# A change to a kernel

A Trainium2 kernel in Tile. Each change is traced through the code before it is run; then its result is given, and at the end why.

## The inputs

From the reference program:

~~~python
D_MODEL = 1024
BATCH = 1
SEQ = 1024
DEPTH = 1
DEC_BATCH = 1
DEC_SEQ = 32
PAST_LEN = 512
CHUNK = 64
D_A = D_MODEL
CONV_A_WIDTH = 31
D_INNER = 2 * D_MODEL
SSM_HEAD_DIM = 64
SSM_HEADS = D_INNER // SSM_HEAD_DIM
SSM_GROUPS = 4
SSM_STATE = 128
CONV_B_WIDTH = 4
D_XBC = D_INNER + 2 * SSM_GROUPS * SSM_STATE
PLE_DIM = 256
IN_SIZES = (D_A, D_A, D_A, D_INNER, D_XBC, SSM_HEADS, D_MODEL, D_MODEL, D_MODEL)
D_IN_TOTAL = sum(IN_SIZES)
DEEPNORM_ALPHA = (2 * DEPTH) ** 0.25
DEEPNORM_BETA = (8 * DEPTH) ** -0.25
LN_EPS = 1e-5
kernel_name = "conformer_mamba2_gated_stream_step"
_first_inputs = setup_inputs
_narrow_inputs = setup_inputs
~~~

The reference program's inputs, by name, type and shape:

~~~text
x_prompt: float32 [1, 1024, 1024]
x_sample: float32 [1, 32, 1024]
cache_conv_a: float32 [1, 1, 30, 1024]
cache_conv_b: float32 [1, 1, 3, 3072]
state_ssm: float32 [1, 1, 32, 64, 128]
p_prompt: float32 [1, 1, 1024, 256]
p_sample: float32 [1, 1, 32, 256]
w_in: float32 [1, 1024, 11296]
b_in: float32 [1, 11296]
conv_a_w: float32 [1, 31, 1024]
conv_a_b: float32 [1, 1024]
norm_a_g: float32 [1, 1024]
norm_a_b: float32 [1, 1024]
w_a_out: float32 [1, 1024, 1024]
conv_b_w: float32 [1, 4, 3072]
conv_b_b: float32 [1, 3072]
dt_bias: float32 [1, 32]
a_log: float32 [1, 32]
d_skip: float32 [1, 32]
gnorm_w: float32 [1, 2048]
w_b_out: float32 [1, 2048, 1024]
w_out: float32 [1, 1024, 1024]
w_ple: float32 [1, 256, 1024]
ln_g: float32 [1, 1024]
ln_b: float32 [1, 1024]
~~~

## The kernel

This version passes the check below. Parts that the changes do not touch are left out, as marked.

~~~python
from collections import deque, defaultdict
import numpy as np
import concourse.bacc as bacc
import concourse.bass as bass
import concourse.tile as tile
from concourse import mybir
from concourse.bass_utils import run_bass_kernel_spmd
F32 = mybir.dt.float32
F32R = mybir.dt.float32r
AF = mybir.ActivationFunctionType
ALU = mybir.AluOpType
P = 128
TP, TS = 1024, 32
NT = TP + TS
GN = NT // 3
GR = [(g * GN, (g + 1) * GN) for g in range(3)]
D = 1024
EPS = 1e-5
ALPHA = 2.0 ** 0.25
KA, KB = 31, 4
LA, LB = KA - 1, KB - 1
WA, WB = NT + LA, NT + LB
O_VAL, O_GLU, O_GATE, O_Z, O_X = 0, 1024, 2048, 3072, 5120
O_B, O_C, O_DT, O_GA, O_GB, O_GP = 7168, 7680, 8192, 8224, 9248, 10272
GATE_OFF = (O_GATE, O_GP, O_GA, O_GB)
G_GATE, G_GA, G_GB = 0, 16, 24
NH = NT // 2
HN = NH // 2
def pair_tiles():
    gate = lambda n: ("gate", n, GATE_OFF[n // 8] + 128 * (n % 8))
# ... lines 31 to 43 stand in the diff
C_BIN = 0
C_CAW = C_BIN + len(TILES)
C_CAB = C_CAW + 8 * KA
# ... lines 47 to 52 left out
C_LNG = C_GNW + 16
C_LNB = C_LNG + 8
C_DT = C_LNB + 8
# ... lines 56 to 63 stand in the diff
        self.free, self.tag, self.stored = [], {}, {}
    def add(self, pool, names, at=0.0):
        self.free.extend((at, pool, n) for n in names)
# ... lines 67 to 80 left out
def emit(nc, tc, I, O, ctx):
    cpool = ctx.enter_context(tc.tile_pool(name="const", bufs=1))
    tpool = ctx.enter_context(tc.tile_pool(name="t", bufs=1))
    dpool = ctx.enter_context(tc.tile_pool(name="scr", bufs=1, space=bass.MemoryType.DRAM))
    cur = [0]
    T, U = Units(cur), Units(cur)
    T.add(tpool, [f"t{i}" for i in range(22)])
    U.add(tpool, [f"u{i}" for i in range(7)])
    guards = [tc.tile_pool(name="x4", bufs=1), tc.tile_pool(name="pw", bufs=1, side="right")]
    xpool, ppw = (g.__enter__() for g in guards)
    psguard = [tc.tile_pool(name="ps0", bufs=1, space=bass.MemoryType.PSUM)]
# ... lines 92 to 96 left out
    def new_psum(name):
        psguard[0].__exit__(None, None, None)
        psguard[0] = tc.tile_pool(name=name, bufs=1, space=bass.MemoryType.PSUM, reuse_waits="tile")
        pspool[0] = psguard[0].__enter__()
    def tget(shape=(P, NT), dtype=F32, name="t"):
        old = lambda x: min(f[0] for f in x.free) if x.free else 1e9
        first = len(T.free) > 0 if cur[0] < S_CL + 12 else old(T) <= old(U)
        return (T if first else U).get(list(shape), dtype, name)
    def tput(*ts):
        for t in ts:
            (T if id(t) in T.tag else U).put(t)
# ... lines 108 to 113 left out
    def tt(out, a, b, op):
        dve[0] += 144 + 1.053 * width(out)
        nc.vector.tensor_tensor(out, a, b, op)
    def stt(out, a, s, b, op0, op1):
        dve[0] += 200 + 1.053 * width(out)
        nc.vector.scalar_tensor_tensor(out, a, s, b, op0, op1)
    def tsc(out, a, s1, s2, op0, op1=None):
# ... lines 121 to 125 left out
    def act(out, a, f=AF.Copy, **kw):
        nc.scalar.activation(out, a, f, **kw)
    def load(dst, src):
        nc.sync.dma_start(dst, src)
    def store(dst, src, *tiles):
        (nc.sync if cur[0] < S_CL else nc.gpsimd).dma_start(dst, src)
        for x in (T, U):
            x.stored.update((id(t), cur[0]) for t in tiles)
        tput(*tiles)
    def mm(out, l, r, start=True, stop=True, more=False):
        nc.tensor.matmul(out, l, r, start=start, stop=stop, skip_group_check=more)
# ... lines 137 to 144 left out
    small = cpool.tile([P, 64], F32, name="small")
# ... lines 146 to 156 left out
    d_gate = dpool.tile([32, P, NT], F32, name="d_gate")
    d_ple = dpool.tile([8, P, NT], F32, name="d_ple")
    d_row = dpool.tile([12, NT], F32, name="d_row")
# ... lines 160 to 165 stand in the diff
    d_expa = dpool.tile([32, NT], F32, name="d_expa")
# ... lines 167 to 173 stand in the diff
        todo[(s, stage)].append((fn, a))
    def run(s, stage):
        lst = todo.pop((s, stage), [])
        for fn, a in lst:
            fn(*a)
    def run_fill(limit):
        while fill and dve[0] < limit:
            it = fill.popleft()
# ... lines 182 to 187 stand in the diff
        if S_WO <= s < S_WO + 2:
            src = d_wo[s - S_WO]
        if src is not None:
            t = wpool.tile([P, 1024], F32, tag="wraw", name=f"wraw{s}", bufs=2)
            load(t, src)
            wraw[s] = t
    def w_split(s):
# ... lines 195 to 197 left out
        hi = wpool.tile([P, 1024], F32R, tag="whi", name=f"whi{s}", bufs=2)
        act(hi, raw)
        lo = wpool.tile([P, 1024], F32R, tag="wlo", name=f"wlo{s}", bufs=2)
        tt(lo, raw, hi[:, :].bitcast(F32), ALU.subtract)
        wsplit[s] = (hi, lo)
    def three(ps, wh, wl, xh, xl, first, last, more=False):
# ... lines 204 to 212 left out
    def slot(s, nm, nk, rhs, evac):
        dve[0] = 0.0
        run(s, "ld0")
        w_load(s + 2)
        run(s, "ld")
        run(s, "st")
        run(s, "d0")
        w_split(s + 1)
        run(s, "a0")
        run(s, "d1")
        ws = wsplit.pop(s)
        if isinstance(ws, list):
            W = lambda q, i: ws[i // 4][q][:, i % 4 * P:i % 4 * P + P]
        else:
            W = lambda q, i: ws[q][:, i * P:i * P + P]
        spread = todo.pop((s, "dx"), [])
        n = 0
        for mi in range(nm):
            for g, (c0, c1) in enumerate(GR):
                ps = psum(bank())
                for k in range(nk):
                    xh, xl = rhs[k]
                    i = mi * nk + k
                    three(ps[:, :GN], W(0, i), W(1, i), xh[:, c0:c1], xl[:, c0:c1], k == 0, k == nk - 1)
                evac(mi, g, ps[:, :GN])
                for fn, a in spread[len(spread) * n // (3 * nm):len(spread) * (n + 1) // (3 * nm)]:
                    fn(*a)
                n += 1
                if n == nm:
                    run(s, "a1")
                elif n == 2 * nm:
                    run(s, "pm")
                    run(s, "a2")
        run(s, "d2")
        run_fill(14200.0 if ("pe", s) in busy else 11000.0)
        run(s, "pe")
        run(s, "end")
    def rows_pe(src):
        ps = psum(5)
        for g, (c0, c1) in enumerate(GR):
            mm(ps[32 * g:32 * g + 32, :GN], ones[:, :32], src[:, c0:c1])
        return ps
    def rows_copy(ps, dst, scale=1.0):
        for g, (c0, c1) in enumerate(GR):
# ... lines 257 to 264 left out
    def rstd_chain(get_v, scale, s, done):
        q = {}
        i = rows[0]
        rows[0] += 2
        o = 11 * 3 * (i // 2 % 2)
        sm = lambda k: root_t[:96, o + RC * k:o + RC * k + RC]
        def stats():
            q["v"] = get_v()
            q["ps"] = rows_pe(q["v"])
        def row():
            rows_copy(q["ps"], q["v"])
        def root():
            act(sm(1), sm(0), AF.Sqrt, bias=epsb[:96], scale=scale)
            tsc(sm(0), sm(0), scale, EPS, ALU.mult, ALU.add)
            nc.vector.reciprocal(sm(1), sm(1))
            newton(sm(1), sm(0), sm(2))
        def move_row():
            store(d_row[i:i + 1, :], q["v"][0:1, :])
            load(sm(0), d_row[i].rearrange("(p c) -> p c", p=96))
            tput(q["v"])
        def move_root():
            store(d_row[i + 1].rearrange("(p c) -> p c", p=96), sm(1))
            done(i + 1)
        at(s + 1, "pm", stats)
        at(s + 1, "a2", row)
        at(s + 1, "end", move_row)
        at(s + 2, "a1", root)
        at(s + 2, "end", move_root)
    H = 32
    X = [(T.get([P, NT], F32R, f"x{k}h"), T.get([P, NT], F32R, f"x{k}l")) for k in range(8)]
    TX = {}
    def tx_get(n, shape=(P, 4, NH)):
        return tuple(xpool.tile(list(shape), F32R, tag=f"{n}{q}", name=f"{n}{q}_{len(shape)}_{shape[1]}", bufs=1) for q in "hl")
# ... lines 298 to 300 left out
    RTAG = {"r11": 1, "r12": 1, "r22": 1, "s1": 1, "s2": 2, "s3": 1}
    def raw_tile(tag, name):
        return ppw.tile([P, 512], F32, tag=tag, name=name, bufs=RTAG[tag])
    def split_tile(j, name):
        return tuple(ppw.tile([P, 512], F32R, tag=f"o{j}{q}", name=f"{name}{q}", bufs=1) for q in "hl")
    def wq_load(i):
        wq.append([raw_tile(("r12", "s1", "r22", "s2")[i], f"wq{i}")])
        load(wq[i][0], I["wp"][i])
    def wq_split(i):
# ... lines 310 to 314 left out
    def p_split(k, g):
        c0, c1 = GR[g]
# ... lines 317 to 319 left out
    for g, (c0, c1) in enumerate(GR):
# ... lines 321 to 323 left out
    R = {}
    def r_quad(i, j):
        R[i, j] = []
        for q in range(2):
            u = tget((P, 2, NH), F32, "xraw")
            k = 4 * i + 2 * q
            load(u, I["xT"][k * P:(k + 2) * P, NH * j:NH * j + NH].rearrange("(k p) c -> p k c", p=P))
            R[i, j].append(u)
# ... lines 332 to 340 stand in the diff
    load(par, I["par"])
# ... lines 342 to 349 stand in the diff
        return I["w1"][2 * i + (q[0] == "2"), :, 512 * (q[1] == "2"):512 * (q[1] == "2") + 512]
# ... lines 351 to 357 stand in the diff
    def pw_hi(i, j, n):
        if i < len(PAIRS):
            pw[i, j] = split_tile(j, f"w{i}_{j}")
            act(pw[i, j][0], pr[i, n])
    def pw_lo(i, j, n):
# ... lines 363 to 403 left out
        src, dst = xq[n]
# ... lines 405 to 414 left out
    def x_sum(n, q):
        r11, r12, r21, r22 = (R[i][q] if i in R else None for i in ((0, 0), (0, 1), (1, 0), (1, 1)))
        if n == "D1":
            tt(r11, r11, r12, ALU.subtract)
        elif n == "T3":
            tt(r12, r22, r12, ALU.subtract)
        elif n == "N2":
            stt(r22, r22, -1.0, r11, ALU.mult, ALU.subtract)
        else:
            stt(r21, r22, -1.0, r21, ALU.mult, ALU.subtract)
    def x_put(i):
        tput(*R.pop(i))
    banks = [3, 4, 5, 6, 7]
    pls = {}
    def ple_group(m, g):
        c0, c1 = GR[g]
        ps = psum(bank())
        wh, wl = wq[m // 2]
# ... lines 433 to 474 stand in the diff
    def dt2():
        e, t, z2, q = dtt["e"][:, :NQ], dtt["t"][:, :NQ], dtt["t"][:, NQ:2 * NQ], dtt["t"][:, 2 * NQ:3 * NQ]
        tsc(t, e, -1.0, 2.0, ALU.mult, ALU.add)
# ... lines 478 to 487 left out
    def dt3():
        p96, z2, cum = (tget((P, NT), F32, n) for n in ("p96", "dts", "dtc"))
        dtt.update(p96=p96, z2=z2, cum=cum)
# ... lines 491 to 497 left out
    def dt4():
# ... lines 499 to 540 left out
    def dt8b():
# ... lines 542 to 544 left out
    def dt8c():
        load(decb[:, :, :], d_dec[:, :].partition_broadcast(P))
    def dt9():
        p96 = dtt["p96"]
        dtt["ps"] = []
        both = psum("A", (P, 2, 512))
        for half, (a, b) in enumerate(((0, 5), (5, 9))):
# ... lines 552 to 556 left out
            dtt["ps"].append(ps)
        drop("p96")
    def dt10():
        for ps, (a, b) in zip(dtt["ps"], ((0, 5), (5, 9))):
            n = min(b, 8) - a
# ... lines 562 to 576 stand in the diff
    wq_split(0)
    for g in range(3):
        for k in range(2):
            p_split(k, g)
    wq_split(1)
# ... lines 582 to 608 stand in the diff
    for q in range(2):
        t_split("t3", (0, 1), q)
    x_put((0, 1))
    pw_hi(0, 4, "s3")
    pw_lo(0, 4, "s3")
    pw_load(1, "s3")
# ... lines 615 to 621 stand in the diff
        return [[(lambda ps, f=lambda u: u: ps[:, :, :HN], t[:, NH * h_:NH * h_ + NH].rearrange("p (g c) -> p g c", g=2))]
                for h_ in range(2)]
    def padded(t, off, tail):
        a = off + NH
        return [[(lambda ps: ps[:, :, :HN], t[:, off:a].rearrange("p (g c) -> p g c", g=2))],
                [(lambda ps: ps[:, 0, :HN], t[:, a:a + HN]), (lambda ps: ps[:, 1, :HN - TS], t[:, a + HN:off + TP]),
                 (lambda ps: ps[:, 1, HN - TS:HN], t[:, tail:tail + TS])]]
    OPND = (lambda k, q: X[k][q][:, :NH], lambda k, q: X[k][q][:, NH:], lambda k, q: TX["n2"][q][:, k, :],
            lambda k, q: X[4 + k][q][:, :NH], lambda k, q: TX["t3"][q][:, k, :], lambda k, q: X[4 + k][q][:, NH:],
            lambda k, q: TX["t4"][q][:, k, :])
    def pair_slot(s, oa, ob, ba, bb):
        i = s - 1
# ... lines 634 to 645 stand in the diff
            for g in range(2):
                c = slice(g * HN, g * HN + HN)
# ... lines 648 to 657 stand in the diff
                for p_, d in oa[1]:
                    act(d, p_(B), AF.Identity, bias=ba)
            elif j == 4:
                for p_, d in ob[1]:
                    act(d, p_(B), AF.Identity, bias=bb, scale=-1.0)
# ... lines 663 to 665 left out
            if j == 0:
# ... lines 667 to 669 left out
                run(s, "d0")
                run(s, "a0")
                run(s, "d1")
            elif j == 2:
                run(s, "a1")
# ... lines 675 to 682 stand in the diff
                    tt(d, d, e, ALU.subtract)
            elif j == 6:
                for p_, d in oa[1]:
                    tt(d, d, p_(C), ALU.add)
            prep_act(i, j)
# ... lines 688 to 694 stand in the diff
        def __init__(self, ap):
            self.ap = ap
        def __getitem__(self, i):
            return self.ap[i]
    ca, ln = {}, {}
    def conv_a_ready(t, s):
        u, sg = ca[t]
        def gate():
# ... lines 703 to 710 left out
        acc = {}
# ... lines 712 to 722 left out
        def end():
# ... lines 724 to 739 left out
        at(s, "d2", later)
    def ssd_group(g, s0, XS, Bt_, Ct_):
        st = {}
        hT = {}
        pend = {}
# ... lines 745 to 751 stand in the diff
            sl = conv_chunks(i)
            nt = sl.stop - sl.start
            st[i] = {}
            def load_l(i=i, sl=sl, nt=nt):
                L = tget((P, 1024), F32, "L")
# ... lines 757 to 765 left out
            def load_e(i=i, sl=sl, nt=nt):
# ... lines 767 to 770 left out
                src = d_expa[8 * g:8 * g + 8, sl].rearrange("(j u) l -> u j l", u=2)
# ... lines 772 to 781 left out
            def prep(i=i, nt=nt):
                d = st[i]
                pX, pB = d["pX"], d["pB"]
                M = sp.tile([P, 640], F32, tag="M", name=f"M{g}_{i}", bufs=2)
                X = sp.tile([P, 512], F32, tag="X", name=f"X{g}_{i}", bufs=1)
# ... lines 787 to 820 left out
            def update(i=i, sl=sl, nt=nt):
                d = st[i]
                y, S = d["y"], d["S"]
                hc = hcols(i)
                act(hc, S)
                for j in range(4):
                    stt(XS[j][:, sl], XS[j][:, sl], col(C_DSK + 4 * g + j), y[:, j * P:j * P + nt], ALU.mult, ALU.add)
                if i >= 7:
                    at(cur[0] + 1, "st", lambda: store(O["ssm"][i - 7, :, 512 * g:512 * g + 512], hc))
                if i == 8:
                    at(cur[0] + 1, "st", lambda: tput(hT["t"]))
            at(s0 + i, "ld0", load_l)
# ... lines 833 to 839 stand in the diff
            todo[(s0 + i + 1, "pe")].insert(0, (pe_d, ()))
            at(s0 + i + 2, "d0", update)
        at(s0 + 10, "d0", lambda: tput(Bt_[0], Ct_[0]))
    XSs, BCs, sgs, zst = {}, {}, {}, {}
    def piece_copy(dst, off, tail, ps, g, f, **kw):
        c0, c1 = GR[g]
        n = min(c1, TP) - c0
# ... lines 847 to 853 stand in the diff
            act(acc[0], vin[:, 0:WB], AF.Identity, bias=col(C_CBB + ct), scale=col(C_CBW + ct * KB))
        def tap(j):
            stt(acc[0], vin[:, j:j + WB], col(C_CBW + ct * KB + j), acc[0], ALU.mult, ALU.add)
        def out():
# ... lines 858 to 876 stand in the diff
        q = {"z": zt}
        def away():
            store(d_z[4 * g + j], zt, zt)
# ... lines 880 to 907 stand in the diff
        load(cw[m], I["w_out"][m])
    def cw_sum(m):
        o = 0 if m == 0 else 8
# ... lines 911 to 918 left out
    def cw_center(m):
        w3 = cw[m][:, :].rearrange("p (k c) -> p k c", k=8)
        tt(w3, w3, wsum[:, 8:].unsqueeze(2).to_broadcast([P, 8, P]), ALU.subtract)
    def cw_store(m):
        t = cw.pop(m)
        store(d_wo[m], t, t)
    def cb_sum(m, t):
        if m == 0:
            cb["S"] = tget(name="cbS")
# ... lines 928 to 933 stand in the diff
        rows_copy(cb["ps"], cb["S"], 1.0 / D)
    def cb_away():
        store(d_row[10:11, :], cb["S"][0:1, :], cb["S"])
    def cb_back():
        cb["S"] = tget(name="cbS")
        load(cb["S"], d_row[10:11, :].partition_broadcast(P))
    def cb_load(m):
        cb[m] = tget(name="cb")
        load(cb[m], d_base[m])
    def cb_center(m):
        tt(cb[m], cb[m], cb["S"], ALU.subtract)
    def cb_store(m):
        t = cb.pop(m)
# ... lines 947 to 965 stand in the diff
            yrb[k // 4] = tget(name="yrb")
            load(yrb[k // 4], d_row[yrow[k // 4]:yrow[k // 4] + 1, :].partition_broadcast(P))
        yraw[k] = tget(name="yraw")
        load(yraw[k], d_yn[k])
    def y_hi(k):
        rb = yrb[k // 4]
# ... lines 972 to 974 left out
        yq[k // 4].append((tget((P, NT), F32R, f"y{k}h"), tget((P, NT), F32R, f"y{k}l")))
        act(yq[k // 4][k % 4][0], yraw[k])
    def y_lo(k):
        hi, lo = yq[k // 4][k % 4]
# ... lines 979 to 988 stand in the diff
            it = fill.popleft()
            if it is not BREAK:
                it()
    def ca_load(t):
# ... lines 993 to 998 left out
    def ln_center(t):
        tt(cat[t], cat[t], ln["S"], ALU.subtract)
    def ln_square(t):
# ... lines 1002 to 1011 left out
    def ag_load(t):
# ... lines 1013 to 1022 left out
    def u_hi(t):
        us.append((tget((P, NT), F32R, f"u{t}h"), tget((P, NT), F32R, f"u{t}l")))
        act(us[t][0], cat[t])
    def u_lo(t):
        hi, lo = us[t]
        tt(lo, cat[t], hi[:, :].bitcast(F32), ALU.subtract)
        tput(cat[t])
    B = S_OB
    def ln_sum(t):
# ... lines 1032 to 1037 left out
    def ln_rb(i):
        ln["rb"] = tget(name="rb")
        load(ln["rb"], d_row[i:i + 1, :].partition_broadcast(P))
    def ln_away():
        store(d_row[11:12, :], ln["S"][0:1, :], ln["S"])
    def ln_back():
        ln["S"] = tget(name="lnS")
# ... lines 1045 to 1075 stand in the diff
        load(gbs[i], d_gate[src])
    def g_sig(i):
        act(gbs[i], gbs[i], AF.Sigmoid)
# ... lines 1079 to 1090 stand in the diff
        load(wor[m], d_wo[m])
    def wo_split(m):
        hi, lo = tget((P, 1024), F32R, "woh"), tget((P, 1024), F32R, "wol")
        act(hi, wor[m])
        tt(lo, wor[m], hi[:, :].bitcast(F32), ALU.subtract)
# ... lines 1096 to 1104 stand in the diff
        def __getitem__(self, j):
            return XSs[self.base + j]
    BIAS = lambda i: col(C_BIN + i)
    def vin_tile(kind, n):
        vin = tget((P, NT + 2 * LB), F32, "vin")
        ct = n if kind == "xs" else (16 + n if kind == "B" else 20 + n)
        nc.vector.memset(vin[:, :LB], 0.0)
        load(vin[:, LB + TP:2 * LB + TP], I["cache_b"][ct * P:(ct + 1) * P, :])
        if kind != "xs":
            BCs[(kind, n)] = []
        def done(t):
            if kind == "xs":
# ... lines 1117 to 1123 stand in the diff
        load(u[:, LA + TP:2 * LA + TP], I["cache_a"][n * P:(n + 1) * P, :])
        return u
    SSD0 = [S_CL + i for i in (1, 10, 19, 28)]
    def gate_spill(gt, n):
        store(d_gate[n], gt, gt)
    def base_tiles(s, ts, ns):
# ... lines 1130 to 1138 left out
        def mul():
            for t in ts:
                p_ = tmp.pop(0)
                tt(t, t, p_, ALU.mult)
                tput(p_)
        def add():
            for t, m in zip(ts, ns):
                x = tmp.pop(0)
                stt(t, x, ALPHA, t, ALU.mult, ALU.add)
                tput(x)
                cb_sum(m, t)
# ... lines 1150 to 1181 left out
    for i, (ta, tb) in enumerate(PAIRS):
        s = i + 1
        cur[0] = s
        ba, bb = BIAS(2 * i), BIAS(2 * i + 1)
        (kind, n, _), (kb, nb, _) = ta, tb
        if kind == "glu":
            sg = tget(name="sg")
            u = uin_tile(n)
            ca[n] = (u, sg)
# ... lines 1191 to 1200 stand in the diff
                at(s + 1, "st", gate_spill, gb, nb)
        else:
# ... lines 1203 to 1210 stand in the diff
    t2pool = ctx.enter_context(tc.tile_pool(name="t2", bufs=1, reuse_waits="tile"))
    spool = tc.tile_pool(name="ssd", bufs=1, reuse_waits="tile")
    sp = spool.__enter__()
    T.add(t2pool, [f"y{i}" for i in range(3)], cur[0])
# ... lines 1215 to 1220 left out
    for ti, (kind, n, _) in enumerate(CLASSIC):
        s = S_CL + ti
        cur[0] = s
        bias = BIAS(2 * len(PAIRS) + ti)
        if ti == 1:
            guards[1].__exit__(None, None, None)
            t3pool = ctx.enter_context(tc.tile_pool(name="t3", bufs=1, side="right", reuse_waits="tile"))
            T.add(t3pool, [f"z{i}" for i in range(10)], cur[0])
        if kind == "z":
            zt = tget(name="zt")
            def evac(mi, g, ps, zt=zt, bias=bias):
                act(zt[:, GR[g][0]:GR[g][1]], ps, AF.Silu, bias=bias)
            g_ = n // 4
            z_tile(g_, n % 4, zt, max(s + 1, SSD0[g_] + 10 + n % 4 // 2))
        elif kind == "glu":
            sg = sgs[n] = tget(name="sg")
            def evac(mi, g, ps, sg=sg, bias=bias):
                act(sg[:, GR[g][0]:GR[g][1]], ps, AF.Sigmoid, bias=bias)
        elif kind == "val":
            u = uin_tile(n)
            ca[n] = (u, sgs.pop(n))
            def evac(mi, g, ps, u=u, bias=bias):
                piece_copy(u, LA, TP + 2 * LA, ps, g, AF.Identity, bias=bias)
            conv_a_ready(n, s + 1)
        else:
            vin, f = vin_tile(kind, n)
            def evac(mi, g, ps, vin=vin, bias=bias):
                piece_copy(vin, LB, TP + 2 * LB, ps, g, AF.Identity, bias=bias)
            f(s)
            if kind == "xs" and n % 4 == 3:
                g_ = n // 4
                ssd_group(g_, SSD0[g_], Late(4 * g_), BCs[("B", g_)], BCs[("C", g_)])
        slot(s, 1, 8, X, evac)
# ... lines 1254 to 1298 stand in the diff
    TQ = ((0, 268), (268, 536), (536, 800), (800, NT))
    QW = 268
    R = {}
    def r_load(tg):
        c0, c1 = TQ[tg]
# ... lines 1304 to 1315 left out
        ps = psum(b)
# ... lines 1317 to 1326 left out
        act(x, x, AF.Identity, scale=col(C_LNG + m), bias=col(C_LNB + m))
# ... lines 1328 to 1330 left out
        st = [psum(5 + i) for i in range(c)]
# ... lines 1332 to 1355 left out
        c0, c1 = TQ[tg]
# ... lines 1357 to 1389 left out
    tiles = [w[:, :, c:c + P].transpose(1, 0, 2) for _, _, c in TILES]
    w1 = np.stack(tiles).reshape(len(tiles), P, 1024)
    wp = f("w_ple")[0].reshape(2, P, 4, 2, P).transpose(2, 1, 3, 0, 4).reshape(4, P, 512)
    wb = f("w_b_out")[0].reshape(4, 4, P, 4, 2, P).transpose(0, 3, 2, 4, 1, 5).reshape(16, P, 1024)
# ... lines 1394 to 1421 left out
OUTS = {"y": (D, NT), "conv_a": (D, 2, LA), "conv_b": (3072, 2, LB), "ssm": (2, P, 2048)}
def kernel(**inputs):
    from contextlib import ExitStack
    arrays = pack(inputs)
    nc = bacc.Bacc("TRN2", target_bir_lowering=False, num_devices=1, dynamic_dma_scratch_size=1024)
    I = {n: nc.dram_tensor(f"in_{n}", a.shape, mybir.dt.from_np(a.dtype), kind="ExternalInput").ap()
# ... lines 1428 to 1434 stand in the diff
        with tc.manual_schedule():
            emit(nc, tc, I, O, ctx)
    r = run_bass_kernel_spmd(nc, [{f"in_{n}": a for n, a in arrays.items()}], core_ids=[0]).results[0]
    y, ca, cb, ssm = (np.asarray(r[f"out_{n}"]) for n in OUTS)
# ... lines 1439 to 1443 left out
~~~

## The check

Each version is built for the chip and then run in the instruction-level simulator with its race detector on. The run must end, and the outputs must be finite and agree with the reference within bounds. A version can fail by a data race, a semaphore race, a deadlock, NaN or inf, wrong values, a read of memory that it has not written, or a refusal by the build. The simulator fills memory that was never written with NaN and refuses most reads of bytes that still belong to an earlier tile. Tile gives a tile its slot at its first write; tiles of one tag take their slots in the order in which the code first writes them, while other ready work may be reordered; a deadlock over slots is found when the kernel is built.

## Change 1, to the kernel above

~~~diff
--- before.py
+++ after.py
@@ -31,13 +31,15 @@
     G = lambda n: (gate(n), gate(n + 1))
     C = lambda t: (("glu", t, O_GLU + 128 * t), ("val", t, O_VAL + 128 * t))
     X = lambda n: ("xs", n, O_X + 128 * n)
-    return [G(0), G(2), C(0), G(8), G(4), C(1), G(10), G(6), C(2), G(12), G(16), C(3), G(14), G(18), C(4), G(20), G(22), C(5),
-            G(24), G(26), C(6), G(28), G(30), C(7), (("B", 0, O_B), ("C", 0, O_C)), (X(0), X(1)), (X(2), X(3))]
+    Z = lambda n: (("z", n, O_Z + 128 * n), ("z", n + 1, O_Z + 128 * n + 128))
+    return [G(0), G(2), C(0), G(8), G(4), G(10), C(1), G(6), G(12), C(2), Z(14), G(14), C(3), Z(12), G(16), C(4), G(18),
+            C(5), G(20), Z(10), C(6), G(22), C(7), G(24), G(26), G(28), G(30), (("B", 0, O_B), ("C", 0, O_C)),
+            (X(0), X(1)), (X(2), X(3))]
 def slot_tiles():
     z = lambda g: [("z", 4 * g + j, O_Z + 128 * (4 * g + j)) for j in range(4)]
     bcx = lambda g: ([("B", g, O_B + 128 * g), ("C", g, O_C + 128 * g)] +
                      [("xs", 4 * g + j, O_X + 128 * (4 * g + j)) for j in range(4)])
-    return bcx(1) + z(0) + bcx(2) + z(1) + bcx(3) + z(2) + z(3)
+    return z(0)[:2] + bcx(1) + z(0)[2:] + z(1)[:1] + bcx(2) + z(1)[1:] + z(2)[:1] + bcx(3) + z(2)[1:2]
 PAIRS = pair_tiles()
 CLASSIC = slot_tiles()
 TILES = [t for p in PAIRS for t in p] + CLASSIC
@@ -56,8 +58,9 @@
 NPAR = C_DT + 3
 S_CL = 1 + len(PAIRS)
 S_OB = S_CL + len(CLASSIC)
-S_OA = S_OB + 16
-S_WO = S_OA + 8
+S_OA = S_OB + 12
+S_Q3 = S_OA + 8
+S_WO = S_Q3 + 4
 class Units:
     def __init__(self, clock):
         self.clock, self.n = clock, 0
@@ -160,6 +163,7 @@
     d_wo = dpool.tile([8, P, 1024], F32, name="d_wo")
     d_base = dpool.tile([8, P, NT], F32, name="d_base")
     d_yn = dpool.tile([16, P, NT], F32, name="d_yn")
+    d_cbs = dpool.tile([P, NT], F32, name="d_cbs")
     d_z = dpool.tile([16, P, NT], F32, name="d_z")
     d_ca = dpool.tile([8, P, NT], F32, name="d_ca")
     d_accp = dpool.tile([32, NT], F32, name="d_accp")
@@ -167,7 +171,6 @@
     d_dec = dpool.tile([32, 9], F32, name="d_dec")
     todo = defaultdict(list)
     busy = set()
-    heavy = set()
     fill = deque()
     BREAK = object()
     def at(s, stage, fn, *a):
@@ -182,6 +185,7 @@
             if it is BREAK:
                 break
             it()
+    DT9 = 6
     wraw, wsplit = {}, {}
     def w_load(s):
         src = I["w_src"].get(s)
@@ -332,9 +336,9 @@
     r_quad(0, 0)
     r_quad(0, 1)
     w0 = ppw.tile([P, 8, H], F32, tag="o0h", name="w0", bufs=1)
-    wdt = xpool.tile([P, 1024], F32R, tag="t3h", name="wdt", bufs=1)
-    wd3 = wdt[:, :].rearrange("p (k c) -> p k c", k=8)
-    nc.gpsimd.memset(wd3[:, :, 64:].bitcast(F32), 0.0)
+    wdt = [ppw.tile([P, 4, P], F32R, tag=f"o1{q}", name=f"wdt{q}", bufs=1) for q in "hl"]
+    for w in wdt:
+        nc.gpsimd.memset(w[:, :, 2 * H:].bitcast(F32), 0.0)
     load(w0, I["wdt"])
     r_quad(1, 0)
     r_quad(1, 1)
@@ -342,8 +346,9 @@
     wq_load(2)
     wq_load(3)
     def wdt_split():
-        act(wd3[:, :, :H], w0)
-        tt(wd3[:, :, H:2 * H], w0, wd3[:, :, :H].bitcast(F32), ALU.subtract)
+        for q, w in enumerate(wdt):
+            act(w[:, :, :H], w0[:, 4 * q:4 * q + 4, :])
+            tt(w[:, :, H:2 * H], w0[:, 4 * q:4 * q + 4, :], w[:, :, :H].bitcast(F32), ALU.subtract)
     pr, pw = {}, {}
     PARTS = {"r11": ("11",), "r12": ("12",), "r22": ("22",), "s1": ("21", "22"), "s3": ("21", "11"), "s2": ("11", "21", "22")}
     def pw_src(i, q):
@@ -351,7 +356,7 @@
     def pw_load(i, n):
         if i < len(PAIRS):
             t = pr[i, n] = raw_tile(n, f"{n}_{i}")
-            nc.gpsimd.dma_start(t, pw_src(i, PARTS[n][0]))
+            (nc.gpsimd if cur[0] else nc.sync).dma_start(t, pw_src(i, PARTS[n][0]))
     def pw_add(i, n, k):
         if i < len(PAIRS):
             nc.gpsimd.dma_start(pr[i, n], pw_src(i, (PARTS[n] + ("12",))[k]), accum_op=ALU.add)
@@ -433,42 +438,43 @@
         for k in range(2):
             w = slice((m % 2 * 2 + k) * P, (m % 2 * 2 + k) * P + P)
             three(ps[:, :GN], wh[:, w], wl[:, w], ph[:, k, c0:c1], pl_[:, k, c0:c1], k == 0, k == 1)
-        if g == 0 and m in (0, 2, 4, 7):
-            both = xpool.tile([P, 2, NT], F32, tag={0: "n2l", 2: "t3l", 4: "t3h", 7: "t3l"}[m], name=f"pl{m}", bufs=1)
+        if g == 0 and m in (0, 2, 4):
+            both = xpool.tile([P, 2, NT], F32, tag={0: "n2l", 2: "t3l", 4: "t3h"}[m], name=f"pl{m}", bufs=1)
             pls[m], pls[m + 1] = both[:, 0, :], both[:, 1, :]
-        if g == 0 and m == 6:
+        if g == 0 and m > 5:
             pls[m] = U.get([P, NT], F32, "pl")
         act(pls[m][:, c0:c1], ps[:, :GN])
         if g == 2:
             load(d_ple[m], pls[m])
-            if m == 6:
+            if m > 5:
                 U.put(pls[m])
     dtps = [psum(g) for g in range(3)]
     def dt_products(k):
         for g, (c0, c1) in enumerate(GR):
             for j, x in enumerate(X[k]):
-                mm(dtps[g][:, :GN], wdt[:, k * P:(k + 1) * P], x[:, c0:c1], k == 0 and j == 0, k == 7 and j == 1)
+                mm(dtps[g][:, :GN], wdt[k // 4][:, k % 4, :], x[:, c0:c1], k == 0 and j == 0, k == 7 and j == 1)
     NQ = NT // 4
     dtt = {}
     def drop(*names):
         tput(*(dtt.pop(n) for n in names))
+    def dt0():
+        t1, e = (tget((P, NT), F32, f"dt{i}") for i in range(2))
+        dtt.update(e=e, t1=t1)
+        for g, (c0, c1) in enumerate(GR):
+            act(t1[:H, c0:c1], dtps[g][H:2 * H, :GN])
+            act(e[:H, c0:c1], dtps[g][:H, :GN])
     def dt1():
-        v, t1, e, t = (tget((P, NT), F32, f"dt{i}") for i in range(4))
-        dtt.update(v=v, t=t, e=e, t1=t1)
+        v, t = (tget((P, NT), F32, f"dt{i}") for i in range(2, 4))
+        dtt.update(v=v, t=t)
+        t1, e = dtt["t1"], dtt["e"]
         tt(small[:H, 40:41], col(C_DT, 1, H), col(C_DT + 1, 1, H), ALU.add)
         act(small[:H, 41:42], col(C_DT + 2, 1, H), AF.Sigmoid)
         act(small[:H, 42:43], col(C_DT + 2, 1, H), AF.Sigmoid, scale=-1.0)
         nc.vector.reciprocal(small[:H, 42:43], small[:H, 42:43])
         tt(small[:H, 41:42], small[:H, 41:42], small[:H, 42:43], ALU.mult)
-        for g, (c0, c1) in enumerate(GR):
-            act(t1[:H, c0:c1], dtps[g][H:2 * H, :GN])
-            a = c0
-            while a < c1:
-                q = a // NQ
-                b = min(c1, (q + 1) * NQ)
-                stt(v[H * q:H * q + H, a - q * NQ:b - q * NQ], dtps[g][:H, a - c0:b - c0], small[:H, 40:41],
-                    t1[:H, a:b], ALU.add, ALU.add)
-                a = b
+        for q in range(4):
+            stt(v[H * q:H * q + H, :NQ], e[:H, q * NQ:(q + 1) * NQ], small[:H, 40:41],
+                t1[:H, q * NQ:(q + 1) * NQ], ALU.add, ALU.add)
         act(t[:, :NQ], v[:, :NQ], AF.Abs)
         act(e[:, :NQ], t[:, :NQ], AF.Sigmoid, scale=-1.0)
         act(v[:, :NQ], v[:, :NQ], AF.Relu)
@@ -562,15 +568,15 @@
             act(tk[:, a:a + n, :], ps[:, :n * 96].rearrange("p (c h) -> p c h", c=n))
             if b == 9:
                 act(tk[:TS, 8, :], ps[:TS, n * 96:n * 96 + 96])
-    for sl_, stage, fn in ((1, "a0", dt2), (1, "a1", dt3), (1, "d2", dt4), (2, "d0", dt5), (2, "d1", dt6), (2, "a1", dt7),
-                           (2, "d2", dt7b), (3, "a0", dt8), (3, "end", dt8b), (4, "end", dt8c), (4, "pe", dt9), (5, "a0", dt10)):
+    for sl_, stage, fn in ((2, "d0", dt1), (3, "d0", dt2), (3, "a1", dt3), (3, "a2", dt4), (4, "d0", dt5), (4, "d1", dt6), (4, "a1", dt7),
+                           (4, "d2", dt7b), (5, "a0", dt8), (5, "end", dt8b), (6, "end", dt8c), (DT9, "pe", dt9), (7, "a0", dt10)):
         at(sl_, stage, fn)
     work = deque()
     def step(n):
         for _ in range(min(n, len(work))):
             f, *a = work.popleft()
             f(*a)
-    for n in ("r11", "s1", "s2", "r12", "s3"):
+    for n in ("r11", "s1", "s2", "s3", "r12"):
         pw_load(0, n)
     for n, k in (("s1", 1), ("s2", 1), ("s3", 1), ("s2", 2)):
         pw_add(0, n, k)
@@ -582,27 +588,36 @@
     xs4 = lambda n: [(x_split, n, k) for k in range(4)]
     xs2 = lambda n: [(x_sum, n, q) for q in range(2)]
     ts2 = lambda n, q: [(t_split, n, q, i) for i in range(2)]
-    work.extend(xs4("B11") + xs4("B12") + xs2("D1") + [(wdt_split,)] + xs4("B21") + xs4("B22") + [(wq_split, 2), (wq_split, 3)])
+    w_ = lambda j, n: [(pw_hi, 0, j, n), (pw_lo, 0, j, n)]
+    work.extend(xs4("B11") + [(wdt_split,)] + xs4("B12") + xs2("D1") + [(wq_split, 2)] + xs4("B21"))
     for m in range(4):
         for g in range(3):
             ple_group(m, g)
             step(2)
     U.put(*praw)
     step(len(work))
+    for k in range(4):
+        dt_products(k)
+    work.extend(xs4("B22") + [(wq_split, 3)] + xs4("D1") + xs2("T3") + w_(0, "r11") + [(pw_load, 1, "r11")] + xs2("N2"))
+    for m in range(4, 6):
+        for g in range(3):
+            ple_group(m, g)
+            step(2)
+    step(len(work))
     pw_load(0, "r22")
-    work.extend(xs2("T3") + xs2("N2") + ts2("n2", (1, 1)) + [(pw_hi, 0, 0, "r11"), (pw_lo, 0, 0, "r11")])
-    step(len(work))
-    for k in range(8):
+    for k in range(4, 8):
         dt_products(k)
-    work.extend(xs4("D1") + [(dt1,), (pw_load, 1, "r11"), (pw_hi, 0, 1, "s1"), (pw_lo, 0, 1, "s1"), (pw_load, 1, "s1"), (pw_load, 1, "s2"), (pw_hi, 0, 2, "s2"),
-                             (pw_lo, 0, 2, "s2"), (pw_add, 0, "s2", 3), (pw_add, 1, "s1", 1), (pw_add, 1, "s2", 1)] + xs2("T4"))
-    for m in range(4, 8):
+    dt0()
+    work.extend(w_(1, "s1") + [(pw_load, 1, "s1")] + ts2("n2", (1, 1)) + w_(2, "s2") + [(pw_add, 0, "s2", 3)])
+    for m in range(6, 8):
         for g in range(3):
             ple_group(m, g)
             step(1)
     step(len(work))
+    pw_load(1, "s2")
     x_put((0, 0))
-    x_put((1, 1))
+    pw_add(1, "s1", 1)
+    pw_add(1, "s2", 1)
     pw_hi(0, 3, "r12")
     pw_lo(0, 3, "r12")
     pw_load(1, "r12")
@@ -615,7 +630,9 @@
     pw_add(1, "s2", 2)
     pw_add(1, "s3", 1)
     for q in range(2):
+        x_sum("T4", q)
         t_split("t4", (1, 0), q)
+    x_put((1, 1))
     x_put((1, 0))
     new_psum("ps1")
     def plain(t):
@@ -634,12 +651,13 @@
         dve[0] = 0.0
         bank2 = lambda b: psum(b, (P, 2, 512))
         q5 = ob[0][0][1]
+        upon = s not in (1, DT9 + 1)
         for j in range(7):
             if j == 0:
                 B = bank2(f"B{i % 2}")
             elif j == 1:
                 C = bank2("C")
-            elif j == 3:
+            if j == (0 if upon else 3):
                 A = bank2("A")
             ps = A if j == 3 else C if j in (1, 5) else B
             wh, wl = pw.pop((i, j))
@@ -648,10 +666,15 @@
                 for k in range(4):
                     w = slice(k * P, k * P + P)
                     three(ps[:, g, :HN], wh[:, w], wl[:, w], OPND[j](k, 0)[:, c], OPND[j](k, 1)[:, c],
-                          k == 0 and j in (0, 1, 3), k == 3, j in (2, 4, 5, 6))
-            if j == 0:
+                          k == 0 and (j < 2 or j == 3 and not upon), k == 3, j > 1)
+            if j == 0 and upon:
+                act(A[:, :, :HN], B[:, :, :HN])
+            elif j == 0:
                 for p_, d in oa[0]:
                     act(d, p_(B), AF.Identity, bias=ba)
+            elif j == 3 and upon:
+                for p_, d in oa[0]:
+                    act(d, p_(A), AF.Identity, bias=ba)
             elif j == 1:
                 act(q5, C[:, :, :HN])
             elif j == 2:
@@ -675,8 +698,9 @@
             elif j == 4:
                 run(s, "pm")
                 run(s, "a2")
-                for p_, d in oa[0]:
-                    tt(d, d, p_(A), ALU.add)
+                if not upon:
+                    for p_, d in oa[0]:
+                        tt(d, d, p_(A), ALU.add)
             elif j == 5:
                 for p_, d in ob[1]:
                     e = p_(FakePs(q5))
@@ -688,7 +712,7 @@
             prep_dve(i, j)
             if j == 5:
                 run(s, "d2")
-            run_fill(2820.0 * (j + 1) - 300.0 - (8000.0 if j < 5 and s in heavy else 0.0))
+            run_fill(2820.0 * (j + 1) - 300.0)
         run(s, "pe")
         run(s, "end")
     class FakePs:
@@ -745,7 +769,7 @@
         def first():
             hT["t"] = tget((P, 1024), F32, "hT")
             load(hT["t"][:, 512:], I["ssm"][:, 512 * g:512 * g + 512])
-        at(s0, "ld", first)
+        at(s0 + 1, "ld", first)
         def hcols(i):
             return hT["t"][:, 512:] if i == 8 else hT["t"][:, :512]
         for i in range(9):
@@ -833,7 +857,7 @@
             at(s0 + i, "a2", decay)
             at(s0 + i, "pe", pe_a)
             busy.add(("pe", s0 + i))
-            at(s0 + i + 1, "ld", load_e)
+            at(s0 + i, "ld", load_e)
             at(s0 + i + 1, "a0", prep)
             at(s0 + i + 1, "a1", pe_o)
             at(s0 + i + 1, "a2", carry)
@@ -847,7 +871,7 @@
         act(dst[:, off + c0:off + c0 + n], ps[:, :n], f, **kw)
         if c1 > TP:
             act(dst[:, tail:tail + TS], ps[:, n:], f, **kw)
-    def conv_b(ct, vin, s, done):
+    def conv_b(ct, vin, s, done, stage="d2"):
         acc = {}
         def tap0():
             acc[0] = tget((P, WB), F32, "cb")
@@ -858,19 +882,17 @@
             store(O["conv_b"][ct * P:(ct + 1) * P, 0, :], vin[:, TP:TP + LB])
             store(O["conv_b"][ct * P:(ct + 1) * P, 1, :], vin[:, NT + LB:NT + 2 * LB], vin)
         def silu():
-            t = tget(name="cbo")
-            act(t[:, :TP], acc[0][:, :TP], AF.Silu)
-            act(t[:, TP:], acc[0][:, WB - TS:], AF.Silu)
-            tput(acc[0])
+            t = acc[0]
+            act(t[:, :TP], t[:, :TP], AF.Silu)
+            act(t[:, TP:NT], t[:, WB - TS:], AF.Silu)
             done(t)
         at(s + 1, "a0", tap0)
-        heavy.add(s + 1)
         def taps():
             for j in range(1, KB):
                 tap(j)
-                if j < KB - 1 and fill and fill[0] is not BREAK and dve[0] < (7000.0 if cur[0] < 10 else 9000.0):
+                if stage == "d2" and j < KB - 1 and fill and fill[0] is not BREAK and dve[0] < 9000.0:
                     fill.popleft()()
-        at(s + 1, "d2", taps)
+        at(s + 1, stage, taps)
         at(s + 2, "st", out)
         todo[(s + 2, "a0")].insert(0, (silu, ()))
     def z_tile(g, j, zt, s):
@@ -880,28 +902,32 @@
         def back():
             q["z"] = tget(name="zt")
             load(q["z"], d_z[4 * g + j])
+        def late_silu():
+            act(q["z"], q["z"], AF.Silu)
         if s - cur[0] > 4:
             at(cur[0] + 1, "st", away)
-            at(s - 1, "ld", back)
+            at(s, "ld", back)
+        if cur[0] < S_CL:
+            at(s, "a1", late_silu)
         def gate():
-            x = XSs[4 * g + j]
+            x = XSs[4 * g + j][:, :NT]
             tt(x, x, q["z"], ALU.mult)
         def square():
-            act(q["z"], XSs[4 * g + j], AF.Square)
+            act(q["z"], XSs[4 * g + j][:, :NT], AF.Square)
         def add():
             if j == 0:
                 zst[g] = q["z"]
             else:
                 tt(zst[g], zst[g], q["z"], ALU.add)
                 tput(q["z"])
-        at(s, "d1", gate)
+        at(s, "pm", gate)
         at(s, "a2", square)
         at(s + 1, "d1", add)
         def spill():
-            store(d_yn[4 * g + j], XSs[4 * g + j], XSs[4 * g + j])
+            store(d_yn[4 * g + j], XSs[4 * g + j][:, :NT], XSs[4 * g + j])
         at(s + 1, "st", spill)
         if j == 3:
-            rstd_chain(lambda: zst[g], 1.0 / 512, s + 1, lambda i: yrow.update({g: i}))
+            rstd_chain(lambda: zst[g], 1.0 / 512, s, lambda i: yrow.update({g: i}))
     cw, cb = {}, {}
     def cw_load(m):
         cw[m] = tget((P, 1024), F32, "cw")
@@ -928,6 +954,11 @@
             act(cb["S"], t)
         else:
             tt(cb["S"], cb["S"], t, ALU.add)
+    def cb_wait():
+        store(d_cbs, cb["S"], cb["S"])
+    def cb_again():
+        cb["S"] = tget(name="cbS")
+        load(cb["S"], d_cbs)
     def cb_mean_pe():
         cb["ps"] = rows_pe(cb["S"])
     def cb_mean():
@@ -947,19 +978,22 @@
         store(d_base[m], t, t)
         if m == 7:
             tput(cb["S"])
-    at(S_CL + 1, "pe", cb_mean_pe)
-    at(S_CL + 2, "a0", cb_mean)
-    at(S_CL + 3, "st", cb_away)
-    at(S_OA - 2, "ld", cb_back)
+    at(max(i + 1 for i, p in enumerate(PAIRS) if p[0][0] == "gate" and 8 <= p[0][1] < 16) + 3, "st", cb_wait)
+    at(S_CL + 2, "ld", cb_again)
+    at(S_CL + 3, "pe", cb_mean_pe)
+    at(S_CL + 4, "a0", cb_mean)
+    at(S_CL + 4, "a1", cb_away)
+    at(S_CL + 5, "ld", cb_back)
     for i, m in enumerate((2, 3, 0, 1, 4, 5, 6, 7)):
-        at(3, "ld" if i < 4 else "a1", cw_load, i)
-        at(3, "d1" if i < 4 else "d2", cw_sum, i)
-        at(S_OA - 2 + i, "ld", cw_load, m)
-        at(S_OA - 1 + i, "d2", cw_center, m)
-        at(S_OA + i, "st", cw_store, m)
-        at(S_OA - 2 + i, "ld", cb_load, i)
-        at(S_OA - 1 + i, "d2", cb_center, i)
-        at(S_OA + i, "st", cb_store, i)
+        at(1 + i // 4, "ld", cw_load, i)
+        at(1 + i // 4, "d2", cw_sum, i)
+        c = S_CL + 1 + i // 2
+        at(c, "ld", cw_load, m)
+        at(c, "d2", cw_center, m)
+        at(c + 1, "st", cw_store, m)
+        at(c + 5, "ld", cb_load, i)
+        at(c + 5, "d2", cb_center, i)
+        at(c + 6, "st", cb_store, i)
     yq, yraw, yrb, yrow = defaultdict(list), {}, {}, {}
     def y_load(k):
         if k % 4 == 0:
@@ -979,10 +1013,12 @@
         tt(lo, yraw[k], hi[:, :].bitcast(F32), ALU.subtract)
         tput(yraw.pop(k))
     for k in range(16):
-        s = S_OB - 2 + k // 2 if k < 4 else S_OB + k - 4 if k < 12 else S_OB + 10 + (k - 12) // 2
-        at(s - 1, "ld", y_load, k)
-        at(s, "a0" if k < 12 else "a1", y_hi, k)
-        at(s, "a1" if k < 12 else "a2", y_lo, k)
+        s = S_OB - 2 + k // 2 if k < 4 else S_OB + k - 4 if k < 8 else S_OB + k // 2 + 2 if k < 12 else S_Q3 + (k - 12) // 2 - 2
+        late = k < 5 or 8 <= k < 12
+        at(s if late else s - 1, "ld", y_load, k)
+        last = k == 3 or 8 <= k < 12
+        at(s, "a2" if last else "a1" if late else "a0", y_hi, k)
+        at(s, "d2" if last else "a2" if late else "a1", y_lo, k)
     cat, ag, us = [None] * 8, {}, []
     def ca_flush():
         while fill:
@@ -1045,31 +1081,32 @@
         load(ln["S"], d_row[11:12, :].partition_broadcast(P))
     def ca_away(t):
         store(d_ca[t], cat[t], cat[t])
-    A0 = B - 17
-    at(A0 - 1, "d2", ca_flush)
+    A0 = S_CL + 6
+    at(S_CL + 3, "d2", ca_flush)
     at(A0 + 1, "pe", ln_mean_pe)
     at(A0 + 2, "a0", ln_mean)
     at(A0 + 2, "a1", ln_away)
-    at(A0 + 3, "ld", ln_back)
+    at(A0 + 5, "ld", ln_back)
     for t in range(8):
-        at(A0 - 1 + t // 4, "ld", ca_load, t)
-        at(A0 + t // 4, "d1", ln_sum, t)
-        c = A0 + 4 + t
-        at(c - 1, "ld", ca_load, t)
-        at(c, "d1", ln_center, t)
-        at(c, "a1", ln_square, t)
+        at(A0 - 3 + t // 2, "ld", ca_load, t)
+        at(A0 - 2 + t // 2, "d1", ln_sum, t)
+        c = A0 + 6 + t
+        at(c, "ld", ca_load, t)
+        at(c, "pm", ln_center, t)
+        at(c, "a2", ln_square, t)
         at(c + 1, "st", ca_away, t)
         todo[(c + 1, "d1")].insert(0, (ln_var, (t,)))
-        at(B + 6 + t, "ld", ca_load, t)
-        at(B + 6 + t, "ld", ag_load, t)
-        at(B + 7 + t, "d1", u_scale, t)
-        at(B + 7 + t, "a1", u_act, t)
-        at(B + 8 + t, "d1", u_mul, t)
-        at(B + 8 + t, "a1", u_hi, t)
-        at(B + 8 + t, "dx", u_lo, t)
-    at(A0 + 12, "st", lambda: tput(ln["S"]))
-    rstd_chain(lambda: ln["V"], 1.0 / D, A0 + 12, lambda i: at(B + 5, "ld", ln_rb, i))
-    at(B + 15, "d0", lambda: tput(ln["rb"]))
+        c = B + (3, 4, 8, 9, 9, 10, 10, 11)[t]
+        at(c - 1, "ld", ca_load, t)
+        at(c - 1, "ld", ag_load, t)
+        at(c, "d1", u_scale, t)
+        at(c, "a1", u_act, t)
+        at(c, "pm", u_mul, t)
+        at(c, "a2", u_hi, t)
+        at(c, "d2", u_lo, t)
+    at(A0 + 14, "st", lambda: tput(ln["S"]))
+    rstd_chain(lambda: ln["V"], 1.0 / D, A0 + 14, lambda i: at(B + 2, "ld", ln_rb, i))
+    at(B + 12, "d0", lambda: tput(ln["rb"]))
     accs, gbs = [None] * 8, {}
     def g_load(i, src):
         gbs[i] = tget(name="gs")
@@ -1079,12 +1116,16 @@
     def gb_mul(m):
         tt(accs[m], accs[m], gbs[m], ALU.mult)
         tput(gbs.pop(m))
+    def gate3(s, m):
+        at(s - 1, "ld", g_load, m, G_GB + m)
+        at(s, "a0", g_sig, m)
     for m in range(8):
         at(S_OA + m - 1, "ld", g_load, m, G_GB + m)
         at(S_OA + m, "a0", g_sig, m)
         at(S_OA + m, "d1", gb_mul, m)
         at(S_OA + m - 1, "ld", g_load, 8 + m, G_GA + m)
         at(S_OA + m, "a0", g_sig, 8 + m)
+        gate3(S_Q3 + m // 2, m)
     wor, wos = {}, {}
     def wo_load(m):
         wor[m] = tget((P, 1024), F32, "wor")
@@ -1096,9 +1137,9 @@
         tput(wor.pop(m))
         wos[m] = (hi, lo)
     for m in (2, 3):
-        at(S_OA + 2 + m, "ld", wo_load, m)
-        at(S_OA + 3 + m, "a1", wo_split, m)
-    at(S_OA + 7, "ld", wo_load, 4)
+        at(S_WO - 6 + m, "ld", wo_load, m)
+        at(S_WO - 5 + m, "a1", wo_split, m)
+    at(S_WO - 1, "ld", wo_load, 4)
     class Late:
         def __init__(self, base):
             self.base = base
@@ -1117,7 +1158,7 @@
                 XSs[n] = t
             else:
                 BCs[(kind, n)].append(t)
-        return vin, lambda s: conv_b(ct, vin, s, done)
+        return vin, lambda s, *a: conv_b(ct, vin, s, done, *a)
     def uin_tile(n):
         u = U.get([P, NT + 2 * LA], F32, "uin")
         nc.vector.memset(u[:, :LA], 0.0)
@@ -1191,10 +1232,13 @@
             oa, ob = plain(sg), padded(u, LA, TP + 2 * LA)
             at(s + 1, "a0", lambda sg=sg: act(sg, sg, AF.Sigmoid))
             conv_a_ready(n, s + 1)
-        elif kind == "gate":
+        elif kind in ("gate", "z"):
             ga, gb = tget(name="ga"), tget(name="gb")
             oa, ob = plain(ga), plain(gb)
-            if 8 <= n < 16:
+            if kind == "z":
+                for z_, m in ((ga, n), (gb, nb)):
+                    z_tile(m // 4, m % 4, z_, SSD0[m // 4] + (12 if m > 11 else 10) + m % 4 // 2)
+            elif 8 <= n < 16:
                 base_tiles(s, (ga, gb), (n - 8, nb - 8))
             else:
                 at(s + 1, "st", gate_spill, ga, n)
@@ -1203,8 +1247,9 @@
             va, fa = vin_tile(kind, n)
             vb, fb = vin_tile(kb, nb)
             oa, ob = padded(va, LB, TP + 2 * LB), padded(vb, LB, TP + 2 * LB)
-            fa(s)
-            fb(s)
+            last = s == len(PAIRS)
+            fa(s, *(() if last else ("a1",)))
+            fb(s, *(() if last else ("a2",)))
         pair_slot(s, oa, ob, ba, bb)
     guards[0].__exit__(None, None, None)
     wpool = ctx.enter_context(tc.tile_pool(name="w", bufs=2, reuse_waits="tile"))
@@ -1254,45 +1299,53 @@
     for x in X:
         tput(*x)
     mg = []
-    for s in range(S_OB, S_OA):
+    for s in range(S_OB, S_WO):
         if s == SSD0[3] + 12:
             spool.__exit__(None, None, None)
             x2pool = ctx.enter_context(tc.tile_pool(name="x2", bufs=1, reuse_waits="tile"))
-            T.add(x2pool, [f"x{i}" for i in range(2)], cur[0])
+            T.add(x2pool, [f"x{i}" for i in range(2)], s)
             banks[:] = [0, 1, 2, 3, 4]
         cur[0] = s
-        q, mp = divmod(s - S_OB, 4)
-        def evac(mi, g, ps, q=q, mp=mp, s=s):
+        if S_OA <= s < S_Q3:
+            def evac(mi, g, ps, m=s - S_OA):
+                c0, c1 = GR[g]
+                a, b = accs[m][:, c0:c1], gbs[8 + m][:, c0:c1]
+                tt(b, b, ps, ALU.mult)
+                tt(a, a, b, ALU.add)
+                if g == 2:
+                    tput(gbs.pop(8 + m))
+            slot(s, 1, 8, us, evac)
+            if s == S_Q3 - 1:
+                for x in us:
+                    tput(*x)
+            continue
+        q, mp = divmod(s - S_OB if s < S_OA else s - S_Q3 + 12, 4)
+        def evac(mi, g, ps, q=q, mp=mp):
             m = 2 * mp + mi
             c0, c1 = GR[g]
             if q == 0:
                 if g == 0:
                     accs[m] = tget(name="acc")
                 act(accs[m][:, c0:c1], ps)
-            else:
-                tt(accs[m][:, c0:c1], accs[m][:, c0:c1], ps, ALU.add)
+                return
+            a = accs[m][:, c0:c1]
+            if q < 3:
+                tt(a, a, ps, ALU.add)
+                return
+            b = gbs[m][:, c0:c1]
+            tt(b, b, ps, ALU.mult)
+            tt(a, a, b, ALU.add)
+            if g == 0:
+                mg.append((tget((P, NT), F32R, f"m{m}h"), tget((P, NT), F32R, f"m{m}l")))
+            hi, lo = mg[m]
+            act(hi[:, c0:c1], a)
+            tt(lo[:, c0:c1], a, hi[:, c0:c1].bitcast(F32), ALU.subtract)
+            if g == 2:
+                tput(gbs.pop(m), accs[m])
         slot(s, 2, 4, yq[q], evac)
         if mp == 3:
             for x in yq.pop(q):
                 tput(*x)
-    for s in range(S_OA, S_WO):
-        cur[0] = s
-        m = s - S_OA
-        def evac(mi, g, ps, m=m):
-            c0, c1 = GR[g]
-            if g == 0:
-                mg.append((tget((P, NT), F32R, f"m{m}h"), tget((P, NT), F32R, f"m{m}l")))
-            hi, lo = mg[m]
-            a, b = accs[m][:, c0:c1], gbs[8 + m][:, c0:c1]
-            tt(b, b, ps, ALU.mult)
-            tt(a, a, b, ALU.add)
-            act(hi[:, c0:c1], a)
-            tt(lo[:, c0:c1], a, hi[:, c0:c1].bitcast(F32), ALU.subtract)
-            if g == 2:
-                tput(gbs.pop(8 + m), accs[m])
-        slot(s, 1, 8, us, evac)
-    for x in us:
-        tput(*x)
     wos[0] = wsplit.pop(S_WO)
     w_split(S_WO + 1)
     wos[1] = wsplit.pop(S_WO + 1)
@@ -1428,7 +1481,7 @@
          for n, a in arrays.items()}
     O = {n: nc.dram_tensor(f"out_{n}", list(s), F32, kind="ExternalOutput").ap() for n, s in OUTS.items()}
     src = {S_CL + i: I["w1"][2 * len(PAIRS) + i] for i in range(len(CLASSIC))}
-    src.update({S_OB + i: I["wb"][i] for i in range(16)})
+    src.update({(S_OB if i < 12 else S_Q3 - 12) + i: I["wb"][i] for i in range(16)})
     src.update({S_OA + i: I["wa"][i] for i in range(8)})
     I["w_src"], I["w_out"] = src, I["wo"]
     with tile.TileContext(nc) as tc, ExitStack() as ctx:
~~~

### Trace

**Step 1, inventory of the diff.**
- `pair_tiles`, `slot_tiles`: three z pairs move into PAIRS, and CLASSIC is reordered.
- Slot constants: `S_OA`, new `S_Q3`, `S_WO`. New DRAM `d_cbs`. `heavy` is removed and `DT9 = 6` added.
- `wdt`: from xpool tag `t3h` to two ppw tiles, tags `o1h`/`o1l`, shape [P,4,P].
- `pw_load`: sync queue while `cur[0]` is 0.
- Ple tiles: m = 6, 7 come from U. `dt0` is split off `dt1`, and the dt stages are later.
- Prologue work is reordered; T4 and `x_put((1, 1))` are later.
- `pair_slot`: PSUM "A" is seeded by ScalarE when `upon`.
- SSD: `first` and `load_e` move. conv_b silu runs in place; taps take a stage. z_tile gains `late_silu` and other stages.
- cb, cw, y, ca, u, gate and wo schedules, the output loop and the weight source map change.

**Step 2, tile counts.** PAIRS has 16 gate pairs (0, 2, 8, 4, 10, 6, 12, 14, 16 to 30), 8 C, 3 Z, one B/C and two X: 30. CLASSIC has 2+6+2+1+6+3+1+6+1 = 28. 60+28 = 88, and before 54+34 = 88, so `C_CAW` keeps its place. z 0 to 9 are classic and 10 to 15 paired, none twice. S_CL = 31, S_OB = 59, S_OA = 71, S_Q3 = 79, S_WO = 83.

**Step 3, seeded PSUM.** `act(A[:, :, :HN], B[:, :, :HN])`, then j == 3 runs with start false. Is the written bit set? The Trainium skill's PSUM page says ScalarE writes leave the bits alone and a matmul without the first flag adds only where the bit is set. Slot 1 is excluded from `upon`; its j == 3, k == 0 starts both banks over columns :264 and all 128 partitions. Slot 2 seeds exactly those columns, so the bits stand. Middle trip: `dt9` at (6, "pe") takes `psum("A", ...)` and can clear bits; slot 7 is excluded and starts afresh. Slot 30 inherits from 29. Arithmetic: A = P(j0)+P(j3), then Identity with `ba` once, and the later add is guarded by `if not upon`. B keeps its j0 product for j == 2.

**Step 4, A's slot and groups.** In slot 7 `dt10` reads the dt9 tile in "a0", run at j == 0, while A is taken at j == 3. No wait points backwards. In other slots the earlier A was last read by j == 3 or 4 of the slot before. `more` is now `j > 1`, so the group check is skipped for j == 3. Whether dt4 to dt8 take "A" stands in omitted lines.

**Step 5, wdt.** w0 is in `o0h`. Memset of columns 64:128 on both halves and `wdt_split` on 0:64 fill all bytes before `dt_products(0)`; `wdt[k // 4][:, k % 4, :]` gives a 128-column operand. The next printed owner of o1, `w_(1, "s1")`, is queued after products 4 to 7. `w_(0, "r11")` takes o0 after `wdt_split` read w0. The tags used by `wq_split` are omitted; that cannot be settled here.

**Step 6, X halves.** D1 appears to overwrite an X half that OPND[1] reads. Does dt see the old B12? Products 0 to 3 precede `xs4("D1")`, and products 4 to 7 need B21 and B22, both split before them. T4 = -r22 - r21 needs r22 after N2; `x_put((1, 1))` now follows T4. `x_put((0, 0))` comes after D1 and N2.

**Step 7, prologue DMA queues.** pw_load(0, "s1") on sync may wait for wq1's release. All loads that `wq_split(1)` needs stand earlier on sync, so ScalarE and VectorE can proceed. Accumulating adds remain on gpsimd behind a tracked write of the same tile. `pw_load(1, "s1")` follows its readers.

**Step 8, dt0/dt1.** e and t1 are written for rows :32, all three column groups. dt1 reads `e[:H, q*NQ:(q+1)*NQ]` for q = 0 to 3, up to column 1056. Both SBUF inputs start at partition 0, and v gets four 32-row blocks. Two units are held where four were, and pl takes two where one was. 16 X + 8 raw + 2 + 2 = 28 of 29.

**Step 9, conv_b silu.** The second `act` reads 1027:1059 and writes 1024:1056 of one tile. Does the overlap harm? The destination trails the source by three in ascending order; the skill's warning concerns VectorE's two-port modes and this is ScalarE. The first act touches only :1024. Gate, square and spill all slice `[:, :NT]`. Taps at (s+1, "a1"/"a2") follow tap0 at "a0" and precede silu at s+2.

**Step 10, SSD and z.** SSD0 = 32, 41, 50, 59. xs15 is at slot 57 and its silu at (59, "a0"), registered first in that stage. Update i = 8 runs at s0+10 "d0", and gate at s0+10 "pm". z10/11 gate at 61, z12/13 at 71, z14/15 at 72: silu "a1", gate "pm", add the next "d1", stats then "pm". Group 3's root lands at (74, "end"), and `y_load(12)` is at 76. `load_e(i+1)` now precedes `prep(i)`: with a single buffer it would wait for the earlier tile's last reader. Its allocation is omitted, so this is the main uncertainty.

**Step 11, rstd rows.** Chains take rows 0 to 9: ln 0, g3 2, g2 4, g0 6, g1 8. ln and g1 share a root_t half: ln root at 53 "a1", g1's load of sm(0) at 53 "end", g1's root at 54 after ln's store. Program order is right and Tile tracks the tile.

**Step 12, cb and ln.** The last base gate pair is at slot 12; `cb_wait` at 15, `cb_again` at 33, mean 34/35, back 36, center 37 to 40, with S freed at the last store in 41. The stage of base `add` is omitted. ln sums at 35 to 38, mean PE at 38, back at 42, center 43 to 50, S released at 51. u tiles are appended in t order at 62 to 70, rb is loaded at 61, and slot 71 consumes them.

**Step 13, output loop.** q0 to q2 run at 59 to 70; y8 to y11 are split at 65/66 before 67. Slots 71 to 78: accs are multiplied by the gb gate in "d1", then the ga product is added. Slots 79 to 82: `gate3` reloads gb under the key popped earlier, and gb·q3 is added. The sum is gb·(q0+q1+q2+q3)+ga·A. y12 to y15 are ready at 78. Source map: i = 12 to 15 at S_Q3-12+i, which matches. mg is appended in order m = 0 to 7.

**Step 14, weighing.** No printed line yields a fault. The riskiest new access is the j == 3 accumulation onto ScalarE's seed, closed by `upon = s not in (1, DT9 + 1)`. What remains is omitted code: load_e's buffers, wq tags and unit capacity. The forecast is that this version passes, with a slot deadlock as the likeliest alternative.

Verdict before the run: it passes the check (chance of passing: 72 in 100).

### Result

The version passed the check. It also gave the right result on a Trainium2 chip.

## Why change 1 passed

A near version deadlocked:

~~~text
DeadlockException: Deadlock detected!
Tile pl4_361 (needed by I-362, InstActivation from kernel.py::130) is waiting for a slot of tag 't3h' of pool 'x4' (bufs=1); all of that tag's slots are held by wdt_143.
Tile ps21_417 (needed by I-418, InstMatmult from kernel.py::139) is waiting for a slot of tag 'b5' of pool 'ps0' (bufs=1); all of that tag's slots are held by ps16_354.
If the tiles on a line above must be live at the same time, raise bufs= for their tag or give some of them another tag.
  line 1486, in kernel: with tile.TileContext(nc) as tc, ExitStack() as ctx:
~~~

From that version to this one:

~~~diff
--- before.py
+++ after.py
@@ -337,7 +337,7 @@
     r_quad(0, 1)
     w0 = ppw.tile([P, 8, H], F32, tag="o0h", name="w0", bufs=1)
-    wdt = xpool.tile([P, 1024], F32R, tag="t3h", name="wdt", bufs=1)
-    wd3 = wdt[:, :].rearrange("p (k c) -> p k c", k=8)
-    nc.gpsimd.memset(wd3[:, :, 64:].bitcast(F32), 0.0)
+    wdt = [ppw.tile([P, 4, P], F32R, tag=f"o1{q}", name=f"wdt{q}", bufs=1) for q in "hl"]
+    for w in wdt:
+        nc.gpsimd.memset(w[:, :, 2 * H:].bitcast(F32), 0.0)
     load(w0, I["wdt"])
     r_quad(1, 0)
@@ -347,6 +347,7 @@
     wq_load(3)
     def wdt_split():
-        act(wd3[:, :, :H], w0)
-        tt(wd3[:, :, H:2 * H], w0, wd3[:, :, :H].bitcast(F32), ALU.subtract)
+        for q, w in enumerate(wdt):
+            act(w[:, :, :H], w0[:, 4 * q:4 * q + 4, :])
+            tt(w[:, :, H:2 * H], w0[:, 4 * q:4 * q + 4, :], w[:, :, :H].bitcast(F32), ALU.subtract)
     pr, pw = {}, {}
     PARTS = {"r11": ("11",), "r12": ("12",), "r22": ("22",), "s1": ("21", "22"), "s3": ("21", "11"), "s2": ("11", "21", "22")}
@@ -452,5 +453,5 @@
         for g, (c0, c1) in enumerate(GR):
             for j, x in enumerate(X[k]):
-                mm(dtps[g][:, :GN], wdt[:, k * P:(k + 1) * P], x[:, c0:c1], k == 0 and j == 0, k == 7 and j == 1)
+                mm(dtps[g][:, :GN], wdt[k // 4][:, k % 4, :], x[:, c0:c1], k == 0 and j == 0, k == 7 and j == 1)
     NQ = NT // 4
     dtt = {}
~~~

The order that could break is `for m in range(4, 6)`, which now puts ple groups 4 and 5 before `dt_products(k)` for k = 4 to 7. Group 4 writes a tile with tag `t3h` in pool `x4` (bufs=1). In the near version `wdt` still held that tag.

The message shows the first two waits. `pl4_361` waits for `wdt_143`, and `ps21_417` waits for bank `b5`, held by `ps16_354`. The rest is likely, read from the code. `ps16` is the product that the blocked activation should drain into `pl4`. With `banks = [3, 4, 5, 6, 7]` rotating, m = 4, g = 0 and m = 5, g = 2 both fall on bank 5. TensorE therefore stops at the last group before products 4 to 7, the only remaining readers of `wdt`, so the slot never comes free.

The kernel before the change also used `t3h` for both tiles. There `for k in range(8): dt_products(k)` ran before `for m in range(4, 8)`, which protected it.

Here the line `wdt = [ppw.tile([P, 4, P], F32R, tag=f"o1{q}"` moves both halves to `o1h` and `o1l`. The next printed owner, `w_(1, "s1")`, is queued after products 4 to 7. The deciding rule comes from the message: a one-slot tag must be released before its next tile.

The trace in hindsight. Step 5 closed the new home of `wdt` correctly, but no step saw that `pl4` takes the old tag `t3h` before products 4 to 7. The trace therefore never says why the move was needed.

Step 8 is false in "16 X + 8 raw + 2 + 2 = 28 of 29": `U.put(pls[m])` returns pl6 before pl7 is taken, so the peak is 27. Its "pl takes two where one was" counts two tiles that are held one at a time.

The other printed counts recompute. Steps 4, 5, 6, 10, 12 and 14 rested partly on left-out lines, and step 6's "appears to" is a guess. The pass settles the doubts over `load_e`, the wq tags and unit capacity, as far as a deadlock goes.

To carry over. When a change moves work ahead of the last readers of a one-slot tile, check whether that work first writes a tile of the same tag, and whether its PSUM banks run out before the readers are reached on TensorE's queue.
